# Two-layer transformer trunk: attention, spatial gating unit and squared-ReLU feed-forward block

A Trainium2 kernel in Tile, and a series of changes to it. Each change is traced through the code, then its result is given.

Weights stream from HBM in 512 KiB pieces, and ScalarE and VectorE split each piece into a float32r high part and a low part, so every product with a piece becomes three TensorE matmuls. The list `steps` holds one entry per piece, per `fast` group half or per `mark`; the main loop runs them in order, keeping loads, highs and lows a few pieces ahead, and the lists `due`, `behind` and `queue` place the other work at later values of `now[0]`. The feed-forward down-projection computes part of its columns with seven products per block, in `fast`, and adds the partial results in the DRAM tiles `far`, or in PSUM for six products of group 0, until `combine` and `turn_back` bring them into `x`. PSUM has four single-slot tags `acc0` to `acc3` and four `aux` slots, all of which are kept in `held` while the down-projection groups run. Semaphores follow the tracked tile accesses, and the order of calls in the code decides which tile of a tag gets a slot first.

## The inputs

The reference program's inputs, by name, type and shape:

~~~text
x: float32 [1, 256, 2048]
norm1_g: float32 [2, 2048]
w_in: float32 [2, 2048, 5120]
gmlp_ln_g: float32 [2, 8, 128]
gmlp_ln_b: float32 [2, 8, 128]
w_spatial: float32 [2, 8, 128, 128]
b_spatial: float32 [2, 8, 128]
w_out: float32 [2, 2048, 2048]
norm2_g: float32 [2, 2048]
w_up: float32 [2, 2048, 8192]
w_down: float32 [2, 8192, 2048]
final_g: float32 [2048]
~~~

## The kernel

This version passes the check below.

~~~python
import math
from contextlib import ExitStack
import concourse.bass as bass
import concourse.tile as tile
from concourse import mybir
from concourse._compat import with_exitstack
F32 = mybir.dt.float32
F32R = mybir.dt.float32r
I32 = mybir.dt.int32
AF = mybir.ActivationFunctionType
OP = mybir.AluOpType
AX = mybir.AxisListType
P = 128
D = 2048
S = 256
DEPTH = 2
KC = D // P
NH = 8
AW = NH * P
INW = 5 * AW
DFF = 4 * D
NORM_EPS = 1e-6
LN_EPS = 1e-5
SCALE = P ** -0.5
GC0 = math.sqrt(2.0 / math.pi)
GC1 = GC0 * 0.044715
MAGIC = float(0x5F3759DF)
BRANCHES = ((128, 1), (512, 4), (2048, 16))
NEG = -1.0e30
RAW_BUFS = 7
HI_BUFS = 6
LO_BUFS = 6
FRONT = ("cosR", "nr", "rv2", "rt2", "nhalf", "mx", "den")
BUDGET = 1.2
ORDER = {1: ((7, 10), (13, 14)), 6: ((11, 14), (1, 2), (6, 7)), 7: ((6, 9), (1, 2)), 8: ()}
FINAL = (7, 7, 6)
LAST = (4, 6, 8, 10, 0, 2, 12, 14)
USUAL = ((7, 9), (2, 3), (13, 14))
WARM = 11
HALVES = 5
D_SCORES, D_NORM, D_TURN, D_VALUES = 2, 1, 3, 2
def constants():
    import numpy as np
    half = P // 2
    inv = (10000.0 ** (-np.arange(half, dtype=np.float64) / half)).astype(np.float32)
    ang = (np.arange(S, dtype=np.float32)[:, None] * inv[None, :]).astype(np.float64)
    cos, sin = np.cos(ang).T, np.sin(ang).T
    cos = np.concatenate([cos, cos], 0)
    sin = np.concatenate([-sin, sin], 0)
    d = P + np.arange(P)[:, None] - np.arange(2 * P)[None, :]
    n = np.zeros(d.shape)
    for window, dilation in BRANCHES:
        n += (d >= 0) & (d <= window) & (d % dilation == 0)
    mask = np.where(n > 0, np.log(np.maximum(n, 1)), NEG)
    tri = np.triu(np.ones((P, P)))
    return np.concatenate([cos, sin, mask, tri, np.eye(P)], 1).astype(np.float32)
@with_exitstack
def trunk(ctx: ExitStack, tc: tile.TileContext, layout, xT, consts, gains, w, b_sp, w_sp, out):
    nc = tc.nc
    ctx.enter_context(tc.manual_schedule())
    cp = ctx.enter_context(tc.tile_pool(name="cp", bufs=1))
    wp = ctx.enter_context(tc.tile_pool(name="wp", bufs=1))
    fp = ctx.enter_context(tc.tile_pool(name="fp", bufs=1))
    hp = ctx.enter_context(tc.tile_pool(name="hp", bufs=1))
    tp = ctx.enter_context(tc.tile_pool(name="tp", bufs=1))
    dp = ctx.enter_context(tc.tile_pool(name="dp", bufs=1, space=bass.MemoryType.DRAM))
    pacc = ctx.enter_context(tc.tile_pool(name="pacc", bufs=1, space=bass.MemoryType.PSUM))
    paux = ctx.enter_context(tc.tile_pool(name="paux", bufs=4, space=bass.MemoryType.PSUM))
    vec, act, pe = nc.vector, nc.scalar, nc.tensor
    ARENA = {}
    for tag, size, copies in (("spb", 1024, 1), ("wsp", 1024, 1), ("vt", 2048, 1), ("k", 512, 2), ("tmpA", 1024, 1),
                              ("q", 512, 1), ("p1", 512, 1), ("p0", 256, 1), ("pt", 384, 2), ("tmpB", 1024, 1)):
        ARENA[tag] = [sum(a[1] * a[2] for a in ARENA.values()), size, copies, 0]
    FIRST = 4096
    shared = [None]
    ar = tp.tile([P, sum(a[1] * a[2] for a in ARENA.values()) - FIRST], F32, name="ar")
    inner_flat = ar[:, 0:2048]
    inner = inner_flat.rearrange("p (k t) -> p k t", k=NH)
    stage, stage_one = ar[:, 2048:3840], ar[:, 3840:4096]
    rest_sums = ar[:, 4096:5120].rearrange("p (k t) -> p k t", k=4)
    def new_shared(dtype):
        shared[0] = tp.tile([P, FIRST], dtype, name="shared", tag="shared", bufs=1)
    def t32(name, shape, bufs=1, tag=None):
        if (tag or name) in ARENA:
            a = ARENA[tag or name]
            o = a[0] + a[3] % a[2] * a[1]
            a[3] += 1
            t = shared[0][:, o:o + math.prod(shape)] if o < FIRST else ar[:, o - FIRST:o - FIRST + math.prod(shape)]
            return t if len(shape) == 1 else t.rearrange("p (a b) -> p a b", a=shape[0])
        pool = fp if (tag or name) in FRONT else tp
        return pool.tile([P, *shape], F32, name=name, tag=tag or name, bufs=bufs)
    bank_at = [0]
    def acc_bank(i=None, of=4):
        if i is None:
            i = bank_at[0] = (bank_at[0] + 1) % of
        return pacc.tile([P, 512], F32, name=f"acc{i}", tag=f"acc{i}")
    def aux_bank():
        return paux.tile([P, 512], F32, name="aux", tag="aux")
    class Sub:
        loads, frees = True, 1
        def __init__(self, *spec):
            self.i = len(layout)
            self.kc, self.n = spec[-2:]
            layout.append(spec)
        def load(self, parts):
            self.raw = wp.tile([P, 1024], F32, name="raw", tag="raw", bufs=RAW_BUFS)
            m = 1024 // parts
            for j in range(parts):
                nc.sync.dma_start(self.raw[:, j * m:(j + 1) * m], w[self.i][:, j * m:(j + 1) * m])
        def high(self, parts, between=None):
            self.h = wp.tile([P, 1024], F32R, name="hi", tag="hi", bufs=HI_BUFS)
            self.hi = self.h.rearrange("p (k n) -> p k n", n=self.n)
            m = 1024 // parts
            for j in range(parts):
                if between and j:
                    between()
                act.activation(self.h[:, j * m:(j + 1) * m], self.raw[:, j * m:(j + 1) * m], AF.Copy)
        def low(self, parts, between=None):
            lo = wp.tile([P, 1024], F32R, name="lo", tag="lo", bufs=LO_BUFS)
            self.lo = lo.rearrange("p (k n) -> p k n", n=self.n)
            m = 1024 // parts
            for j in range(parts):
                r = slice(j * m, (j + 1) * m)
                if between and j:
                    between()
                vec.tensor_tensor(lo[:, r], self.raw[:, r], self.h[:, r].bitcast(F32), op=OP.subtract)
    class Top(Sub):
        def high(self, parts):
            h = wp.tile([P, 1024], F32R, name="hi", tag="hi", bufs=HI_BUFS)
            self.hi = h[:, 0:512].rearrange("p (k n) -> p k n", k=2)
            act.activation(self.hi, self.left(), AF.Copy)
        def low(self, parts):
            lo = wp.tile([P, 1024], F32R, name="lo", tag="lo", bufs=LO_BUFS)
            self.lo = lo[:, 0:512].rearrange("p (k n) -> p k n", k=2)
            vec.tensor_tensor(self.lo, self.left(), self.hi.bitcast(F32), op=OP.subtract)
        def left(self):
            return self.raw.rearrange("p (k n) -> p k n", k=2)[:, :, 0:256]
        def right(self):
            return self.raw.rearrange("p (k n) -> p k n", k=2)[:, :, 256:512]
        frees = 0
    class Bottom(Sub):
        left, right, frees = Top.left, Top.right, 0
    class Sums(Sub):
        loads = False
        def __init__(self, top, bottom, second):
            self.top, self.bottom, self.second = top, bottom, second
            self.n = 512
        def high(self, parts):
            t, b = self.top, self.bottom
            self.raw = (b if self.second else t).raw
            if not self.second:
                vec.tensor_tensor(t.left(), t.right(), t.left(), op=OP.subtract)
                vec.tensor_tensor(t.right(), b.right(), t.right(), op=OP.subtract)
            Sub.high(self, 1)
            if not self.second:
                vec.tensor_tensor(b.right(), b.right(), t.left(), op=OP.subtract)
                vec.tensor_tensor(b.left(), b.right(), b.left(), op=OP.subtract)
    con = cp.tile([P, 1024], F32, name="con")
    cols = cp.tile([P, (2 * DEPTH + 1) * KC + 2 * DEPTH * NH], F32, name="cols")
    g_all = cols[:, 0:(2 * DEPTH + 1) * KC].rearrange("p (a b) -> p a b", b=KC)
    lnb = cols[:, (2 * DEPTH + 1) * KC:].rearrange("p (a b c) -> p a b c", a=DEPTH, b=2)
    cos, sin = con[:, 0:256], con[:, 256:512]
    mask, tri, ident = con[:, 512:768], con[:, 768:896], con[:, 896:1024]
    ones = cp.tile([P, P], F32, name="ones")
    x = cp.tile([P, KC, S], F32, name="x")
    hs = hp.tile([P, KC, 2, S], F32R, name="hs")
    warm = cp.tile([P, 2], F32, name="warm")
    queue, due, behind = [], [], []
    now = [0]
    def later(delay, cost, fn):
        queue.append((now[0] + delay, cost, fn))
    def soon(delay, fn):
        due.append((now[0] + delay, fn))
    def run_due(calls=due):
        for item in [i for i in calls if i[0] <= now[0]]:
            calls.remove(item)
            item[1]()
    def run_queue(budget):
        while queue and queue[0][0] <= now[0] and budget > 0:
            _, cost, fn = queue.pop(0)
            budget -= cost
            fn()
    def run_until(done):
        while not done():
            queue.pop(0)[2]()
    def flush():
        for calls in (due, behind):
            while calls:
                calls.pop(0)[1]()
        run_until(lambda: not queue)
    class Norm:
        def __init__(self, g):
            self.g = g
            self.acc = []
        def chunks(self, c):
            self.chunks_high(c)
            self.chunks_low(c)
        def chunks_high(self, c, n=2):
            for j in range(c, c + n):
                act.activation(hs[:, j, 0, :], x[:, j, :], AF.Copy, scale=g_all[:, self.g, j:j + 1])
        def chunks_low(self, c, n=2):
            for j in range(c, c + n):
                vec.scalar_tensor_tensor(hs[:, j, 1, :], x[:, j, :], g_all[:, self.g, j:j + 1],
                                         hs[:, j, 0, :].bitcast(F32), op0=OP.mult, op1=OP.subtract)
        def square(self, c, alone=False):
            sq = t32("nsq", [2, S], tag="cross", bufs=2) if self.acc else t32("nacc", [2, S])
            if alone:
                for j in range(2):
                    act.activation(sq[:, j, :], x[:, c + j, :], AF.Square)
            else:
                act.activation(sq, x[:, c:c + 2, :], AF.Square)
            if not self.acc or alone:
                self.acc.append(sq)
            else:
                vec.tensor_tensor(self.acc[0], self.acc[0], sq, op=OP.add)
        def gain(self, c):
            for j in range(c, c + 2):
                act.activation(x[:, j, :], x[:, j, :], AF.Copy, scale=g_all[:, self.g, j:j + 1])
        def factor(self, root=None):
            ps = aux_bank()
            parts = [a[:, j, :] for a in self.acc for j in range(2)]
            for n, a in enumerate(parts):
                for tt in range(2):
                    pe.matmul(ps[:, tt:tt + 1], lhsT=a[:, tt * P:(tt + 1) * P], rhs=ones[:, 0:1],
                              start=(n == 0 and tt == 0), stop=(n == len(parts) - 1), skip_group_check=True)
            self.r = t32("nr", [2])
            rsqrt(vec, self.r, ps[:, 0:2], 1.0 / D, NORM_EPS, [2], root)
        def spread(self, copy=True):
            self.ps = aux_bank()
            for tt in range(2):
                pe.matmul(self.ps[:, tt * P:(tt + 1) * P], lhsT=self.r[:, tt:tt + 1].to_broadcast([P, P]), rhs=ident,
                          start=(tt == 0), stop=True, skip_group_check=True)
            if not copy:
                return
            self.R = t32("nR", [S])
            act.activation(self.R, self.ps[:, 0:S], AF.Copy)
    def rsqrt(e, y, src, scale, eps, shape, root=None):
        tag = "x".join(map(str, shape))
        v = t32("rv", shape, tag=f"rv{tag}")
        t = t32("rt", shape, tag=f"rt{tag}")
        if root is not None:
            act.activation(y, src, AF.Sqrt, bias=root, scale=scale)
        vec.tensor_scalar(v, src, scale, eps, op0=OP.mult, op1=OP.add)
        if root is not None:
            vec.reciprocal(y, y)
        else:
            vec.tensor_scalar(t.bitcast(I32), v.bitcast(I32), 1, None, op0=OP.logical_shift_right)
            e.tensor_scalar(y.bitcast(I32), t.bitcast(I32), -1.0, MAGIC, op0=OP.mult, op1=OP.add)
        for _ in range(3 if root is None else 1):
            if e is vec:
                vec.scalar_tensor_tensor(t, y, -0.5, y, op0=OP.mult, op1=OP.mult)
                vec.tensor_tensor(t, t, v, op=OP.mult)
                vec.scalar_tensor_tensor(y, t, 1.5, y, op0=OP.add, op1=OP.mult)
                continue
            e.tensor_tensor(t, y, y, op=OP.mult)
            e.tensor_tensor(t, t, v, op=OP.mult)
            e.tensor_scalar(t, t, -0.5, 1.5, op0=OP.mult, op1=OP.add)
            e.tensor_tensor(y, y, t, op=OP.mult)
    steps = []
    left_over = []
    summed, sum_parts = [True], [None]
    def sums_ready():
        run_until(lambda: summed[0])
    def collect(fn, *args, **kw):
        n = len(steps)
        fn(*args, **kw)
        part = steps[n:]
        del steps[n:]
        return part
    def transposed(name, l, row0, nk, col0, ncols, moving, after, between=None, apart=False, of=4, cols=None):
        cols = cols or range(0, ncols, 256)
        order = [(c, k) for c in cols for k in range(0, nk, 4)]
        if between:
            h = nk // 8
            order[h:2 * h], order[2 * h:3 * h] = order[2 * h:3 * h], order[h:2 * h]
        accs = {}
        for n, (c, k0) in enumerate(order):
            if between and n == nk // 4:
                mark(between)
            wt = Sub(name, l, row0 + k0 * P, col0 + c, 4, 256)
            def mm(wt=wt, k0=k0, c=c):
                two = apart and c == cols[-1]
                if k0 == 0:
                    accs[c] = [acc_bank(of=of), acc_bank(of=of)] if two else acc_bank(of=of)
                ps = accs[c]
                for cb in range(2):
                    o = ps[cb][:, 0:S] if two else ps[:, cb * S:(cb + 1) * S]
                    for k in range(4):
                        if cb == 0 and k == 1 and left_over:
                            left_over.pop()()
                        xs = moving(k0 + k)
                        hi = wt.hi[:, k, cb * P:(cb + 1) * P]
                        last = k0 + k == nk - 1
                        pe.matmul(o, lhsT=hi, rhs=xs[:, 0, :], start=(k0 + k == 0 and (two or cb == 0)), stop=False,
                                  skip_group_check=True)
                        pe.matmul(o, lhsT=wt.lo[:, k, cb * P:(cb + 1) * P], rhs=xs[:, 0, :], start=False, stop=False,
                                  skip_group_check=True)
                        pe.matmul(o, lhsT=hi, rhs=xs[:, 1, :], start=False, stop=last, skip_group_check=True)
            steps.append((wt, mm, (lambda c=c: after(c, accs[c])) if k0 + 4 == nk else None))
    def fast(name, l, row0, col0, tiles, slots, fresh, last, done):
        o = []
        for p in range(2):
            top, bottom = (cls(name, l, row0 + (4 * h + 2 * p) * P, col0, 2, 512) for h, cls in enumerate((Top, Bottom)))
            upper, lower = Sums(top, bottom, False), Sums(top, bottom, True)
            def mm(p=p, top=top, bottom=bottom, upper=upper, lower=lower):
                if p == 0:
                    o.extend(slots())
                half = tiles[0][0]
                sums_ready()
                extra = sum_parts[0]
                left, right = slice(0, 256), slice(256, 512)
                def product(n, a, lower_rows, tt, b, cols):
                    for k in range(2):
                        xh, xl = (a[:, 4 * lower_rows + 2 * p + k, i, tt * P:(tt + 1) * P] for i in range(2))
                        hi, lo = b.hi[:, k, cols], b.lo[:, k, cols]
                        pe.matmul(o[n], lhsT=xh, rhs=hi, start=(p == 0 and k == 0 and n in fresh), stop=False,
                                  skip_group_check=True)
                        pe.matmul(o[n], lhsT=xh, rhs=lo, start=False, stop=False, skip_group_check=True)
                        pe.matmul(o[n], lhsT=xl, rhs=hi, start=False, stop=(n in last and p == 1 and k == 1),
                                  skip_group_check=True)
                for n, args in enumerate((
                        (half, 0, 0, top, left), (half, 1, 0, bottom, left), (extra, 1, 0, bottom, right),
                        (extra, 1, 1, upper, left), (extra, 0, 1, upper, right), (extra, 0, 0, lower, right))):
                    product(n, *args)
                left_over.append(lambda: product(6, half, 1, 1, lower, left))
            steps.append(((top, bottom, upper, lower), mm, (lambda: done(o)) if p and done else None))
    def natural(name, l, col0, ncols, after):
        for c in range(0, ncols, 512):
            acc = [None]
            for k0 in range(0, KC, 2):
                wt = Sub(name, l, k0 * P, col0 + c, 2, 512)
                def mm(wt=wt, k0=k0, acc=acc):
                    if k0 == 0:
                        acc[0] = [acc_bank(), acc_bank()]
                    for k in range(2):
                        for tt in range(2):
                            xh = hs[:, k0 + k, 0, tt * P:(tt + 1) * P]
                            xl = hs[:, k0 + k, 1, tt * P:(tt + 1) * P]
                            hi, lo = wt.hi[:, k, :], wt.lo[:, k, :]
                            ps = acc[0][tt]
                            pe.matmul(ps, lhsT=xh, rhs=hi, start=(k0 + k == 0), stop=False)
                            pe.matmul(ps, lhsT=xh, rhs=lo, start=False, stop=False)
                            pe.matmul(ps, lhsT=xl, rhs=hi, start=False, stop=(k0 + k == KC - 1))
                steps.append((wt, mm, (lambda c=c, acc=acc: after(c, acc[0])) if k0 + 2 == KC else None))
    def mark(fn):
        steps.append((None, fn, None))
    def from_hs(k):
        return hs[:, k, :, :]
    def from_tiles(tiles, n):
        return lambda k: tiles[k // n][0][:, k % n, :, :]
    def new_half(cell):
        cell[0] = tp.tile([P, NH, 2, S], F32R, name="half", tag="half", bufs=2)
    def gelu(z, u, then):
        act.activation(u, z, AF.Square)
        def inner():
            vec.scalar_tensor_tensor(u, u, GC0 / (4 * GC1), z, op0=OP.add, op1=OP.mult)
            act.activation(u, u, AF.Tanh, scale=8 * GC1)
            soon(1, outer)
        def outer():
            then(u, z)
        soon(1, inner)
    def pair(ps):
        return ps.rearrange("p (a b) -> p a b", a=2)
    def update(norm, c, ps, final, last):
        alone = last and final and c == KC - 2
        for j in range(2) if alone else [slice(0, 2)]:
            xj = x[:, c + j, :] if alone else x[:, c:c + 2, :]
            vec.tensor_tensor(xj, xj, ps[j][:, 0:S] if alone else pair(ps)[:, j, :], op=OP.add)
        if final:
            if not last:
                norm.chunks(c)
            norm.square(c, alone)
            if last:
                norm.gain(c)
    def layer(l, n1, n2, n3, last):
        par = {}
        def start():
            if l == 0:
                nc.scalar.dma_start(con, consts)
            new_shared(F32)
            sb = t32("spb", [NH, P])
            nc.scalar.dma_start(sb, bass.AP(tensor=b_sp.tensor, offset=b_sp.offset + l * AW,
                                            ap=[[0, P], [P, NH], [1, P]]))
            ws = t32("wsp", [NH, P])
            nc.scalar.dma_start(ws, w_sp[l])
            par["spb"], par["wsp"] = sb, ws
            nc.gpsimd.tensor_tensor(ws, ws, tri[:, None, :].to_broadcast([P, NH, P]), op=OP.mult)
            par["vt"] = t32("vt", [2, AW])
            par["heads"] = par["normed"] = 0
        def shift():
            for i in range(2):
                ps = aux_bank()
                pe.matmul(ps, lhsT=ones, rhs=par["wsp"][:, 4 * i:4 * i + 4, :].rearrange("p a b -> p (a b)"),
                          start=True, stop=True)
                for g in range(4 * i, 4 * i + 4):
                    sb = par["spb"][:, g, :]
                    vec.scalar_tensor_tensor(sb, ps[:, (g - 4 * i) * P:(g - 4 * i + 1) * P], lnb[:, l, 1, g:g + 1], sb,
                                             op0=OP.mult, op1=OP.add)
        if l:
            mark(start)
        mix_a, mix_g = [None], [None]
        qk = {}
        turned = []
        def after_v(c, ps):
            if l == 0 and c == 0:
                soon(7, lambda: values_in(c, ps))
            else:
                values_in(c, ps)
        def values_in(c, ps):
            for tt in range(2):
                act.activation(par["vt"][:, tt, c:c + 512], ps[tt], AF.Copy, scale=n1.r[:, tt:tt + 1])
        def rope():
            n1.spread()
            n1.cos, n1.sin = t32("cosR", [S]), t32("sinR", [S])
            vec.tensor_tensor(n1.cos, cos, n1.ps[:, 0:S], op=OP.mult)
            vec.tensor_tensor(n1.sin, sin, n1.ps[:, 0:S], op=OP.mult)
            n1.half = t32("nhalf", [2])
            vec.tensor_scalar(n1.half, n1.r, 0.5, None, op0=OP.mult)
        def after_qk(name, j, ps):
            o = t32(name, [2, S], bufs=2 if name == "k" else 1)
            ps = pair(ps)
            sw = t32("sw", [2, S], bufs=1, tag="tmpA")
            h = P // 2
            act.activation(sw[0:h], ps[h:P], AF.Copy)
            act.activation(sw[h:P], ps[0:h], AF.Copy)
            vec.tensor_tensor(o, ps, n1.cos[:, None, :].to_broadcast([P, 2, S]), op=OP.mult)
            vec.tensor_tensor(sw, sw, n1.sin[:, None, :].to_broadcast([P, 2, S]), op=OP.mult)
            vec.tensor_tensor(o, o, sw, op=OP.add)
            qk[name] = o
            if name == "q":
                q, k = qk["q"], qk["k"]
                later(D_SCORES, 3.0, lambda: scores(j, q, k))
        def scores(j, q, k):
            if turned:
                values(*turned.pop())
            else:
                spare = aux_bank()
                for h in range(2):
                    pe.matmul(spare[:, h * P:(h + 1) * P], lhsT=ones, rhs=ident, start=(h == 0), stop=True,
                              skip_group_check=True)
            s1, s0 = aux_bank(), aux_bank()
            for h in range(2):
                pe.matmul(s1[:, h * S:(h + 1) * S], lhsT=q[:, h, P:S], rhs=k[:, h, :], start=(h == 0), stop=True,
                          skip_group_check=True)
            for h in range(2):
                pe.matmul(s0[:, h * P:(h + 1) * P], lhsT=q[:, h, 0:P], rhs=k[:, h, 0:P], start=(h == 0), stop=True,
                          skip_group_check=True)
            p1, p0 = t32("p1", [2, S], bufs=1), t32("p0", [2, P], bufs=1)
            m = t32("mx", [2, 2])
            den = t32("den", [2, 2])
            for n, (s, p, w) in enumerate(((s1, p1, S), (s0, p0, P))):
                vec.scalar_tensor_tensor(p, s[:, 0:2 * w].rearrange("p (a b) -> p a b", a=2), SCALE,
                                         mask[:, None, 2 * P - w:].to_broadcast([P, 2, w]), op0=OP.mult, op1=OP.add)
                vec.tensor_reduce(m[:, n, :], p, axis=AX.X, op=OP.max, negate=True)
                for h in range(2):
                    act.activation(p[:, h, :], p[:, h, :], AF.Exp, bias=m[:, n, h:h + 1],
                                   accum_out=den[:, n, h:h + 1])
            later(D_NORM, 1.5, lambda: normalise(j, p1, p0, den))
        def normalise(j, p1, p0, den):
            vec.reciprocal(den, den)
            for n, p in enumerate((p1, p0)):
                for h in range(2):
                    act.activation(p[:, h, :], p[:, h, :], AF.Copy, scale=den[:, n, h:h + 1])
            later(D_TURN, 0.5, lambda: turn(j, p1, p0))
        def turn(j, p1, p0):
            pts = []
            for h in range(2):
                ps = aux_bank()
                for n, src in enumerate((p0[:, h, :], p1[:, h, 0:P], p1[:, h, P:S])):
                    pe.transpose(ps[:, n * P:(n + 1) * P], src, ident)
                pt = t32("pt", [3 * P], bufs=2)
                act.activation(pt, ps[:, 0:3 * P], AF.Copy)
                pts.append(pt)
            turned.append((j, pts))
            if j == 3:
                later(D_VALUES, 1.0, lambda: values(*turned.pop()))
        def values(j, pts):
            ps = aux_bank()
            vt = par["vt"]
            for h in range(2):
                c = (2 * j + h) * P
                pe.matmul(ps[:, h * S:(h + 1) * S], lhsT=vt[:, 0, c:c + P], rhs=pts[h][:, 0:S], start=(h == 0),
                          stop=False, skip_group_check=True)
                pe.matmul(ps[:, h * S + P:(h + 1) * S], lhsT=vt[:, 1, c:c + P], rhs=pts[h][:, S:3 * P], start=False,
                          stop=True, skip_group_check=True)
            if mix_a[0] is None:
                new_half(mix_a)
            to_half(mix_a[0], 2 * j, ps.rearrange("p (a b) -> p a b", a=2))
            par["heads"] += 1
        def to_half(t, c, src, wait=False):
            act.activation(t[:, c:c + 2, 0, :], src, AF.Copy)
            def low():
                vec.tensor_tensor(t[:, c:c + 2, 1, :], src, t[:, c:c + 2, 0, :].bitcast(F32), op=OP.subtract)
            if wait:
                behind.append((now[0] + 1, low))
            else:
                low()
        def after_gv(c, ps):
            z, u = t32("gz", [2, 512], tag="tmpB"), t32("gu", [2, 512], tag="tmpA")
            for tt in range(2):
                act.activation(z[:, tt, :], ps[tt], AF.Copy, scale=n1.half[:, tt:tt + 1])
            def then(u, z):
                run_until(lambda: par["heads"] == 4)
                if c == 0:
                    par["y"] = t32("gy", [2, AW], tag="vt")
                    par["mv"] = t32("mv", [2, NH, 2])
                vec.scalar_tensor_tensor(par["y"][:, :, c:c + 512], u, 1.0, z, op0=OP.add, op1=OP.mult)
                later(1, 1.5, lambda: stats(c // P))
            gelu(z, u, then)
        def stats(g0):
            y, mv = par["y"], par["mv"]
            st = t32("bst", [2, 4, 6])
            for tt in range(2):
                for g in range(4):
                    vec.bn_stats(st[:, tt, g, :], y[:, tt, (g0 + g) * P:(g0 + g + 1) * P])
            for tt in range(2):
                for g in range(4):
                    vec.bn_aggr(mv[:, tt, g0 + g, :], st[:, tt, g, :])
            later(0, 1.0, lambda: layer_norm(g0))
        def layer_norm(g0):
            y, mv = par["y"], par["mv"]
            r = t32("lr", [2, 4])
            rsqrt(nc.gpsimd, r, mv[:, :, g0:g0 + 4, 1], 1.0, LN_EPS, [2, 4])
            for g in range(4):
                for tt in range(2):
                    yg = y[:, tt, (g0 + g) * P:(g0 + g + 1) * P]
                    nc.gpsimd.tensor_scalar(yg, yg, mv[:, tt, g0 + g, 0:1], r[:, tt, g:g + 1],
                                            op0=OP.subtract, op1=OP.mult)
            par["normed"] += 4
        def spatial(g0):
            run_until(lambda: par["normed"] > g0)
            ps = aux_bank()
            for h in range(2):
                for c in range(2):
                    pe.matmul(ps[:, (2 * h + c) * P:(2 * h + c + 1) * P],
                              lhsT=par["y"][:, c, (g0 + h) * P:(g0 + h + 1) * P],
                              rhs=par["wsp"][:, g0 + h, :], start=(h == 0 and c == 0), stop=True, skip_group_check=True)
            return ps
        def after_gu(c, ps):
            z, u = t32("uz", [2, S], tag="tmpB"), t32("ug", [2, S], tag="tmpA")
            vec.scalar_tensor_tensor(z, pair(ps), 0.5, n1.R[:, None, :].to_broadcast([P, 2, S]), op0=OP.mult, op1=OP.mult)
            def then(u, z):
                ps = spatial(c // P)
                vec.scalar_tensor_tensor(u, u, 1.0, z, op0=OP.add, op1=OP.mult)
                soon(1, lambda: gate(c // P, u, ps))
            gelu(z, u, then)
        def gate(g0, u, ps):
            sp = t32("sp", [2, S], tag="cross", bufs=2)
            for h in range(2):
                g = g0 + h
                vec.scalar_tensor_tensor(sp[:, h, :].rearrange("p (a b) -> p a b", a=2),
                                         ps[:, h * S:(h + 1) * S].rearrange("p (a b) -> p a b", a=2),
                                         lnb[:, l, 0, g:g + 1],
                                         par["spb"][:, g, None, :].to_broadcast([P, 2, P]),
                                         op0=OP.mult, op1=OP.add)
            vec.tensor_tensor(u, u, sp, op=OP.mult)
            if mix_g[0] is None:
                new_half(mix_g)
            to_half(mix_g[0], g0, u)
        base = len(steps)
        natural("w_in", l, 2 * AW, AW, after_v)
        d = 0
        if l == 0:
            d = 9
            for i in range(KC // 4):
                hook(base + 6 + i, lambda i=i: (n1.square(4 * i), n1.square(4 * i + 2)))
            hook(base + 4, start)
        hook(base + d + 3, n1.factor)
        hook(base + d + 6, rope)
        hook(base + d + 8, shift)
        for j in range(4):
            transposed("w_in", l, 0, KC, AW + j * 256, 256, from_hs, lambda c, ps, j=j: after_qk("k", j, ps))
            transposed("w_in", l, 0, KC, j * 256, 256, from_hs, lambda c, ps, j=j: after_qk("q", j, ps))
        natural("w_in", l, 4 * AW, AW, after_gv)
        transposed("w_in", l, 0, KC, 3 * AW, AW, from_hs, after_gu)
        both = from_tiles([mix_a, mix_g], NH)
        transposed("w_out", l, 0, KC, 0, D, both, lambda c, ps: update(n2, c // P, ps, True, False), between=flush)
        hid = [[None] for _ in range(8)]
        def wide(t):
            return t[:, None, :].to_broadcast([P, 2, S])
        def squared():
            n2.spread()
            n2.r2, n2.R2 = t32("nr2", [2]), t32("nR2", [S])
            act.activation(n2.r2, n2.r, AF.Square)
            act.activation(n2.R2, n2.R, AF.Square)
        def after_down(e, c, ps):
            if e == 8:
                update(n3, c, ps, True, last)
            elif c < 12:
                vec.tensor_tensor(pair(ps), pair(ps), wide(n2.R2), op=OP.mult)
                update(n3, c, ps, False, last)
            elif e == 1:
                act.activation(rest_sums[:, c - 12:c - 10, :], pair(ps), AF.Copy)
            else:
                y = rest_sums[:, c - 12:c - 10, :]
                vec.tensor_tensor(y, y, pair(ps), op=OP.add)
        def rest_in(c):
            y = rest_sums[:, c - 12:c - 10, :]
            vec.tensor_tensor(y, y, wide(n2.R2), op=OP.mult)
            vec.tensor_tensor(x[:, c:c + 2, :], x[:, c:c + 2, :], y, op=OP.add)
        def after_up(e):
            def f(c, ps):
                if hid[e][0] is None:
                    new_half(hid[e])
                z = inner[:, c // P:c // P + 2, :]
                if e < 7:
                    act.activation(z, pair(ps), AF.Relu)
                else:
                    vec.scalar_tensor_tensor(z, pair(ps), 0.0, wide(n2.R), op0=OP.max, op1=OP.mult)
                act.activation(z, z, AF.Square)
                to_half(hid[e][0], c // P, z, True)
                if c == 768:
                    summed[0] = False
                    if e == 0:
                        new_shared(F32R)
                        sum_parts[0] = shared[0].rearrange("p (k h t) -> p k h t", k=NH, h=2)
                    later(1, 1.5, sums)
            return f
        def sums():
            a11, a12, a21, a22 = (inner[:, 4 * k:4 * k + 4, t * P:(t + 1) * P] for t in range(2) for k in range(2))
            vec.tensor_tensor(a22, a21, a22, op=OP.add)
            vec.tensor_tensor(a21, a11, a21, op=OP.subtract)
            vec.tensor_tensor(a11, a22, a11, op=OP.subtract)
            vec.tensor_tensor(a12, a12, a11, op=OP.subtract)
            def parts(k):
                to_half(sum_parts[0], k, inner[:, k:k + 2, :])
                summed[0] = k == 6
            for k in range(0, 8, 2):
                later(0, 0.6, lambda k=k: parts(k))
        def combine(place, c, banks, o=None):
            d1, d2, d3, d5, d7, d6, d4 = (place[:, 256 * n:256 * (n + 1)] for n in range(7))
            p1, p2, p3, p5, p7, p6, p4 = o or (d1, d2, d3, d5, d7, d6, d4)
            if o:
                act.activation(d1, p1, AF.Copy)
            vec.tensor_tensor(d2, d1, p2, op=OP.add)
            vec.tensor_tensor(d6, d1, p6, op=OP.add)
            vec.tensor_tensor(d7, d6, p7, op=OP.add)
            vec.tensor_tensor(d6, d6, p5, op=OP.add)
            vec.tensor_tensor(d3, d6, p3, op=OP.add)
            vec.tensor_tensor(d4, d7, d4, op=OP.subtract)
            if o:
                vec.tensor_tensor(d4, d4, p4, op=OP.subtract)
            vec.tensor_tensor(d7, d7, p5, op=OP.add)
            def scale():
                for tt, out in enumerate(((d2, d3), (d4, d7))):
                    for d in out:
                        act.activation(d, d, AF.Copy, scale=n2.r2[:, tt:tt + 1])
            soon(3, scale)
            wait = 6 if o else 7
            soon(wait, lambda: turn_back(c, d2, d4, banks[0]))
            soon(wait + (1 if o else 2), lambda: turn_back(c + 2, d3, d7, banks[1]))
        def turn_back(c, first, second, bank):
            ps = bank()
            for j in range(2):
                for tt, src in enumerate((first, second)):
                    o = j * S + tt * P
                    pe.transpose(ps[:, o:o + P], src[:, j * P:(j + 1) * P], ident)
            soon(1, lambda: update(n3, c, ps, False, last))
        def halves(bank):
            return [bank[:, 0:256], bank[:, 256:512]]
        held = []
        def sevenths():
            if not held:
                held.extend(h for _ in range(4) for h in halves(aux_bank()))
            return held[6:8]
        def slots_first():
            seventh = sevenths()[1]
            return held[0:6] + [seventh]
        def slots_other(g, banks):
            seventh = sevenths()[g - 1]
            banks[:] = [acc_bank(2), acc_bank(3), acc_bank(1 - bank_at[0])]
            return [h for b in banks for h in halves(b)] + [seventh]
        far = [dp.tile([P, 256 if g == 0 else 7 * 256], F32, name=f"far{l}{g}") for g in range(3)]
        def put(e, g, r):
            src = stage[:, r] if g else stage_one
            nc.gpsimd.dma_start(far[g][:, r], src, **({} if e == max(g, 1) else {"accum_op": OP.add}))
        def seventh_out(e, o):
            act.activation(stage_one, o[6], AF.Copy)
            put(e, 0, slice(0, 256))
        def first_done(e):
            def f(o):
                if e < 7:
                    soon(5, lambda: seventh_out(e, o))
                else:
                    soon(10, lambda: nc.gpsimd.dma_start(stage[:, 1536:1792], far[0]))
                    soon(14, lambda: combine(stage, 0, [aux_bank] * 2, o))
                    for i, c in enumerate((12, 14)):
                        soon(17 + 2 * i, lambda c=c: rest_in(c))
            return f
        def other_done(e, g, banks):
            here = [lambda i=i: acc_bank(i) for i in (2, 3)]
            def rest(o):
                act.activation(stage[:, 1536:1792], o[6], AF.Copy)
                for i in range(4):
                    soon(2 * i, lambda r=slice(512 * i, min(512 * (i + 1), 1792)): move(r))
                if e == FINAL[g]:
                    soon(9, lambda: combine(stage, 4 * g, here))
            def move(r):
                if e < FINAL[g]:
                    put(e, g, r)
                else:
                    nc.gpsimd.dma_start(stage[:, r], far[g][:, r], accum_op=OP.add)
            def f(o):
                for i in (2, 0, 1):
                    act.activation(stage[:, 512 * i:512 * (i + 1)], banks[i], AF.Copy)
                soon(5, lambda: rest(o))
            return f
        base = len(steps)
        for e in range(9):
            up, down, quick = [], [], []
            if e == 8:
                mark(lambda: bank_at.__setitem__(0, 1))
            if e < 8:
                up = collect(transposed, "w_up", l, 0, KC, e * 1024, 1024, from_hs, after_up(e), of=2)
            if e:
                w = 512 * len(ORDER.get(e, USUAL))
                hidden = [hid[e - 1]]
                down = collect(transposed, "w_down", l, (e - 1) * 1024, 8, w, D - w, from_tiles(hidden, NH),
                               lambda c, ps, e=e, w=w: after_down(e, (c + w) // P, ps),
                               apart=last and e == 8, of=2 if e < 8 else 4,
                               cols=None if e < 8 else [c * P for c in LAST])
                for g, at in enumerate(ORDER.get(e, USUAL)):
                    banks = []
                    quick += zip(at, collect(fast, "w_down", l, (e - 1) * 1024, 512 * g, hidden,
                                             (lambda g=g, banks=banks: slots_other(g, banks)) if g else slots_first,
                                             (0, 2, 4, 6) if g or e == 1 else (6,), range(7) if g or e == 7 else (6,),
                                             other_done(e, g, banks) if g else first_done(e)))
            quick = dict(quick)
            for i, one in enumerate(up + down):
                if i in quick:
                    steps.append(quick[i])
                steps.append(one)
        if last:
            hook(base + 4, lambda: act.activation(warm[:, 0:1], ones[:, 0:1], AF.Sqrt))
        hook(base + 1, n2.factor)
        hook(base + 2, squared)
    hooks = {}
    def hook(i, fn):
        hooks.setdefault(i, []).append(fn)
    norms = [Norm(i) for i in range(2 * DEPTH + 1)]
    for l in range(DEPTH):
        layer(l, norms[2 * l], norms[2 * l + 1], norms[2 * l + 2], l == DEPTH - 1)
    subs = [u for wt, _, _ in steps if wt is not None for u in (wt if isinstance(wt, tuple) else (wt,))]
    n_load, n_high, n_low, n_raw = [0], [0], [0], [0]
    xv = xT.rearrange("(k p) t -> p k t", p=P)
    def load_more():
        while n_load[0] < len(subs):
            if not subs[n_load[0]].loads:
                n_load[0] += 1
                continue
            if n_raw[0] == RAW_BUFS:
                return
            c = 2 * n_load[0]
            if 0 < c < KC:
                nc.sync.dma_start(x[:, c:c + 2, :], xv[:, c:c + 2, :])
            subs[n_load[0]].load(2 if n_load[0] < HALVES else 1)
            n_load[0] += 1
            n_raw[0] += 1
    def high_to(n, parts=1):
        while n_high[0] < min(n, len(subs)):
            if not subs[n_high[0]].loads:
                low_to(n_high[0] - subs[n_high[0]].second)
            subs[n_high[0]].high(parts)
            n_high[0] += 1
    def low_to(n, parts=1):
        while n_low[0] < min(n, len(subs)):
            subs[n_low[0]].low(parts)
            n_raw[0] -= subs[n_low[0]].frees
            n_low[0] += 1
    nc.scalar.dma_start(x[:, 0:1, :], xv[:, 0:1, :])
    nc.scalar.dma_start(cols, gains)
    nc.scalar.dma_start(x[:, 1:2, :], xv[:, 1:2, :])
    vec.memset(ones, 1.0)
    vec.memset(warm[:, 1:2], NORM_EPS)
    act.activation(warm[:, 0:1], ones[:, 0:1], AF.Tanh)
    spare = aux_bank()
    for _ in range(WARM):
        pe.matmul(spare[:, 0:P], lhsT=ones, rhs=ones, start=True, stop=True)
    load_more()
    for i in range(2):
        one = i == 0
        subs[i].high(2, lambda: norms[0].chunks_high(2 * i, 2 - one))
        subs[i].low(2, lambda: norms[0].chunks_low(2 * i, 2 - one))
        if one:
            norms[0].chunks_high(1, 1)
            norms[0].chunks_low(1, 1)
    n_high[0] = n_low[0] = 2
    n_raw[0] -= 2
    done = 0
    for n, (wt, mm, after) in enumerate(steps):
        now[0] = done
        if wt is None:
            mm()
        else:
            ahead = min(2 + max(done - 10, 0) // 2, LO_BUFS - 2)
            if done + 2 < KC // 2:
                norms[0].chunks(2 * done + 4)
            high_to(min(done + 2 + ahead, HALVES), 2)
            high_to(done + 2 + ahead)
            run_due()
            low_to(min(done + 1 + ahead, HALVES), 2)
            low_to(done + 1 + ahead)
            run_due(behind)
            load_more()
            mm()
            done += len(wt) if isinstance(wt, tuple) else 1
            if after is not None:
                after()
        for fn in hooks.get(n, []):
            fn()
        run_queue(BUDGET)
    flush()
    n = norms[-1]
    n.factor(warm[:, 1:2])
    n.spread(copy=False)
    ov = out.rearrange("(k p) t -> p k t", p=P)
    for c, w in [(0, 1), (1, 1)] + [(c, 2) for c in range(2, KC, 2)]:
        r = slice(c, c + w)
        vec.tensor_tensor(x[:, r, :], x[:, r, :], n.ps[:, None, 0:S].to_broadcast([P, w, S]), op=OP.mult)
        nc.sync.dma_start(ov[:, r, :], x[:, r, :])
def kernel(x, norm1_g, w_in, gmlp_ln_g, gmlp_ln_b, w_spatial, b_spatial, w_out, norm2_g, w_up, w_down, final_g):
    import numpy as np
    import concourse.bacc as bacc
    from concourse.bass_utils import run_bass_kernel_spmd
    a = {k: np.asarray(v) for k, v in locals().items() if k not in ("np", "bacc", "run_bass_kernel_spmd")}
    gains = np.stack([v for l in range(DEPTH) for v in (a["norm1_g"][l], a["norm2_g"][l])] + [a["final_g"]])
    norm = np.stack([a["gmlp_ln_g"], a["gmlp_ln_b"]], 1)
    arrays = {
        "xT": a["x"][0].T,
        "consts": constants(),
        "gains": np.concatenate([gains.reshape(-1, P).T, norm.reshape(-1, P).T], 1),
        "b_sp": a["b_spatial"],
        "w_sp": a["w_spatial"].transpose(0, 3, 1, 2),
    }
    arrays = {f"in_{k}": np.ascontiguousarray(v) for k, v in arrays.items()}
    nc = bacc.Bacc("TRN2", target_bir_lowering=False, num_devices=1)
    def dram(k, shape, kind="ExternalInput"):
        return nc.dram_tensor(k, shape, F32, kind=kind).ap()
    ap = {k: dram(k, v.shape) for k, v in arrays.items()}
    count = sum(a[k].size for k in ("w_in", "w_out", "w_up", "w_down")) // (P * 1024)
    layout = []
    with tile.TileContext(nc) as tc:
        trunk(tc, layout, ap["in_xT"], ap["in_consts"], ap["in_gains"], dram("in_w", (count, P, 1024)),
              ap["in_b_sp"], ap["in_w_sp"], dram("out", (D, S), "ExternalOutput"))
    w = np.empty((count, P, 1024), np.float32)
    for i, (k, l, r0, c0, kc, n) in enumerate(layout):
        w[i].reshape(P, kc, n)[:] = a[k][l, r0:r0 + kc * P, c0:c0 + n].reshape(kc, P, n).transpose(1, 0, 2)
    arrays["in_w"] = w
    r = run_bass_kernel_spmd(nc, [arrays], core_ids=[0])
    return np.ascontiguousarray(r.results[0]["out"].T)[None]
~~~

## The check

Each version is built for the chip and then run in the instruction-level simulator with its race detector on. The run must end, and the outputs must be finite and agree with the reference within bounds. A version can fail by a data race (a PSUM bank conflict among them), a semaphore race, a deadlock, NaN or inf, wrong values, a read of memory that it has not written, or a refusal by the build. The simulator fills memory that was never written with NaN and refuses most reads of bytes that still belong to an earlier tile. Tile gives a tile its slot at its first write; tiles of one tag take their slots in the order in which the code first writes them, while other ready work may be reordered; a deadlock over slots is found when the kernel is built.

## Change 1, to the kernel above

~~~diff
--- before.py
+++ after.py
@@ -32,12 +32,13 @@
 LO_BUFS = 6
 FRONT = ("cosR", "nr", "rv2", "rt2", "nhalf", "mx", "den")
 BUDGET = 1.2
-ORDER = {1: ((7, 10), (13, 14)), 6: ((11, 14), (1, 2), (6, 7)), 7: ((6, 9), (1, 2)), 8: ()}
+ORDER = {1: ((7, 10), (13, 14)), 6: ((12, 15), (2, 3), (7, 8)), 7: ((7, 10), (2, 3)), 8: ()}
 FINAL = (7, 7, 6)
 LAST = (4, 6, 8, 10, 0, 2, 12, 14)
 USUAL = ((7, 9), (2, 3), (13, 14))
 WARM = 11
 HALVES = 5
+BEHIND, BETWEEN = 3, 2
 D_SCORES, D_NORM, D_TURN, D_VALUES = 2, 1, 3, 2
 def constants():
     import numpy as np
@@ -192,6 +193,7 @@
         def __init__(self, g):
             self.g = g
             self.acc = []
+            self.folded = False
         def chunks(self, c):
             self.chunks_high(c)
             self.chunks_low(c)
@@ -216,9 +218,13 @@
         def gain(self, c):
             for j in range(c, c + 2):
                 act.activation(x[:, j, :], x[:, j, :], AF.Copy, scale=g_all[:, self.g, j:j + 1])
+        def fold(self):
+            a, = self.acc
+            vec.tensor_tensor(a[:, 0, :], a[:, 0, :], a[:, 1, :], op=OP.add)
+            self.folded = True
         def factor(self, root=None):
             ps = aux_bank()
-            parts = [a[:, j, :] for a in self.acc for j in range(2)]
+            parts = [a[:, j, :] for a in self.acc for j in range(1 if self.folded else 2)]
             for n, a in enumerate(parts):
                 for tt in range(2):
                     pe.matmul(ps[:, tt:tt + 1], lhsT=a[:, tt * P:(tt + 1) * P], rhs=ones[:, 0:1],
@@ -286,16 +292,16 @@
                 for cb in range(2):
                     o = ps[cb][:, 0:S] if two else ps[:, cb * S:(cb + 1) * S]
                     for k in range(4):
-                        if cb == 0 and k == 1 and left_over:
-                            left_over.pop()()
                         xs = moving(k0 + k)
-                        hi = wt.hi[:, k, cb * P:(cb + 1) * P]
-                        last = k0 + k == nk - 1
-                        pe.matmul(o, lhsT=hi, rhs=xs[:, 0, :], start=(k0 + k == 0 and (two or cb == 0)), stop=False,
-                                  skip_group_check=True)
-                        pe.matmul(o, lhsT=wt.lo[:, k, cb * P:(cb + 1) * P], rhs=xs[:, 0, :], start=False, stop=False,
-                                  skip_group_check=True)
-                        pe.matmul(o, lhsT=hi, rhs=xs[:, 1, :], start=False, stop=last, skip_group_check=True)
+                        hi, lo = (t[:, k, cb * P:(cb + 1) * P] for t in (wt.hi, wt.lo))
+                        first, last = k0 + k == 0 and (two or cb == 0), k0 + k == nk - 1
+                        for j, (lhs, rhs) in enumerate(((hi, 0), (lo, 0), (hi, 1))):
+                            if left_over and 3 * k + j == BETWEEN:
+                                for call in left_over:
+                                    call()
+                                left_over.clear()
+                            pe.matmul(o, lhsT=lhs, rhs=xs[:, rhs, :], start=(first and j == 0), stop=(last and j == 2),
+                                      skip_group_check=True)
             steps.append((wt, mm, (lambda c=c: after(c, accs[c])) if k0 + 4 == nk else None))
     def fast(name, l, row0, col0, tiles, slots, fresh, last, done):
         o = []
@@ -433,11 +439,6 @@
         def scores(j, q, k):
             if turned:
                 values(*turned.pop())
-            else:
-                spare = aux_bank()
-                for h in range(2):
-                    pe.matmul(spare[:, h * P:(h + 1) * P], lhsT=ones, rhs=ident, start=(h == 0), stop=True,
-                              skip_group_check=True)
             s1, s0 = aux_bank(), aux_bank()
             for h in range(2):
                 pe.matmul(s1[:, h * S:(h + 1) * S], lhsT=q[:, h, P:S], rhs=k[:, h, :], start=(h == 0), stop=True,
@@ -565,6 +566,7 @@
             for i in range(KC // 4):
                 hook(base + 6 + i, lambda i=i: (n1.square(4 * i), n1.square(4 * i + 2)))
             hook(base + 4, start)
+        hook(base + d + 2, n1.fold)
         hook(base + d + 3, n1.factor)
         hook(base + d + 6, rope)
         hook(base + d + 8, shift)
@@ -668,7 +670,7 @@
             return held[0:6] + [seventh]
         def slots_other(g, banks):
             seventh = sevenths()[g - 1]
-            banks[:] = [acc_bank(2), acc_bank(3), acc_bank(1 - bank_at[0])]
+            banks[:] = [acc_bank(1 - bank_at[0]), acc_bank(2), acc_bank(3)]
             return [h for b in banks for h in halves(b)] + [seventh]
         far = [dp.tile([P, 256 if g == 0 else 7 * 256], F32, name=f"far{l}{g}") for g in range(3)]
         def put(e, g, r):
@@ -683,7 +685,7 @@
                     soon(5, lambda: seventh_out(e, o))
                 else:
                     soon(10, lambda: nc.gpsimd.dma_start(stage[:, 1536:1792], far[0]))
-                    soon(14, lambda: combine(stage, 0, [aux_bank] * 2, o))
+                    soon(15, lambda: combine(stage, 0, [aux_bank] * 2, o))
                     for i, c in enumerate((12, 14)):
                         soon(17 + 2 * i, lambda c=c: rest_in(c))
             return f
@@ -701,7 +703,7 @@
                 else:
                     nc.gpsimd.dma_start(stage[:, r], far[g][:, r], accum_op=OP.add)
             def f(o):
-                for i in (2, 0, 1):
+                for i in range(3):
                     act.activation(stage[:, 512 * i:512 * (i + 1)], banks[i], AF.Copy)
                 soon(5, lambda: rest(o))
             return f
@@ -732,6 +734,7 @@
                 steps.append(one)
         if last:
             hook(base + 4, lambda: act.activation(warm[:, 0:1], ones[:, 0:1], AF.Sqrt))
+        hook(base, n2.fold)
         hook(base + 1, n2.factor)
         hook(base + 2, squared)
     hooks = {}
~~~

The diff moves several `ORDER` positions, issues the left-over product at `BETWEEN`, adds `fold` before `factor`, drops the spare matmuls in `scores`, and reorders the banks in `slots_other`. Two things are to be checked: whether `fold` runs after every `square` has been added to a single `acc` tile, and whether `turn_back` is done with `acc2`, `acc3` and `stage` before the next group takes them.

In layer 0 the eight `n1.square` calls sit on hooks `base + 6` to `base + 9`; `n1.fold` sits on `base + d + 2`, which is `base + 11`, and `factor` on `base + 12`. Layer 1 gets its squares from layer 0's `e == 8` updates, and `n2` from the `w_out` updates, all in steps before `base`. In these updates `alone` is false, so `acc` holds one tile, `a, = self.acc` unpacks it, and `factor` then sums the folded half alone. The final norm keeps `folded` false and both halves.

`now[0]` rises by 1 per `transposed` step and by 4 per `fast` step. Counted from the first step of `e == 6`, group 2 ends at 20, `rest` runs at 25, `combine` at 34, `turn_back` at 41 and 43, and their updates at 42 and 44. Group 1 of `e == 7` calls `slots_other` at 46 and writes `stage` at 51. Its own `combine` runs at 65, its last `turn_back` at 74 and update at 75. Group 0 loads `stage` at 76, and `acc2` is next taken at 84. Every reader precedes the next owner.

Verdict: it passes the check.

Result: the version passed the check.

## Change 2, on top of change 1

~~~diff
--- before.py
+++ after.py
@@ -32,7 +32,7 @@
 LO_BUFS = 6
 FRONT = ("cosR", "nr", "rv2", "rt2", "nhalf", "mx", "den")
 BUDGET = 1.2
-ORDER = {1: ((7, 10), (13, 14)), 6: ((12, 15), (2, 3), (7, 8)), 7: ((7, 10), (2, 3)), 8: ()}
+ORDER = {1: ((7, 10), (13, 14)), 6: ((12, 15), (2, 3), (9, 10)), 7: ((7, 10), (2, 3)), 8: ()}
 FINAL = (7, 7, 6)
 LAST = (4, 6, 8, 10, 0, 2, 12, 14)
 USUAL = ((7, 9), (2, 3), (13, 14))
@@ -193,7 +193,6 @@
         def __init__(self, g):
             self.g = g
             self.acc = []
-            self.folded = False
         def chunks(self, c):
             self.chunks_high(c)
             self.chunks_low(c)
@@ -218,13 +217,9 @@
         def gain(self, c):
             for j in range(c, c + 2):
                 act.activation(x[:, j, :], x[:, j, :], AF.Copy, scale=g_all[:, self.g, j:j + 1])
-        def fold(self):
-            a, = self.acc
-            vec.tensor_tensor(a[:, 0, :], a[:, 0, :], a[:, 1, :], op=OP.add)
-            self.folded = True
         def factor(self, root=None):
             ps = aux_bank()
-            parts = [a[:, j, :] for a in self.acc for j in range(1 if self.folded else 2)]
+            parts = [a[:, j, :] for a in self.acc for j in range(2)]
             for n, a in enumerate(parts):
                 for tt in range(2):
                     pe.matmul(ps[:, tt:tt + 1], lhsT=a[:, tt * P:(tt + 1) * P], rhs=ones[:, 0:1],
@@ -315,20 +310,23 @@
                 sums_ready()
                 extra = sum_parts[0]
                 left, right = slice(0, 256), slice(256, 512)
+                calls = []
                 def product(n, a, lower_rows, tt, b, cols):
                     for k in range(2):
                         xh, xl = (a[:, 4 * lower_rows + 2 * p + k, i, tt * P:(tt + 1) * P] for i in range(2))
                         hi, lo = b.hi[:, k, cols], b.lo[:, k, cols]
-                        pe.matmul(o[n], lhsT=xh, rhs=hi, start=(p == 0 and k == 0 and n in fresh), stop=False,
-                                  skip_group_check=True)
-                        pe.matmul(o[n], lhsT=xh, rhs=lo, start=False, stop=False, skip_group_check=True)
-                        pe.matmul(o[n], lhsT=xl, rhs=hi, start=False, stop=(n in last and p == 1 and k == 1),
-                                  skip_group_check=True)
+                        for j, (lhs, rhs) in enumerate(((xh, hi), (xh, lo), (xl, hi))):
+                            calls.append(lambda k=k, j=j, lhs=lhs, rhs=rhs: pe.matmul(
+                                o[n], lhsT=lhs, rhs=rhs, start=(p == 0 and k == 0 and j == 0 and n in fresh),
+                                stop=(n in last and p == 1 and k == 1 and j == 2), skip_group_check=True))
                 for n, args in enumerate((
                         (half, 0, 0, top, left), (half, 1, 0, bottom, left), (extra, 1, 0, bottom, right),
-                        (extra, 1, 1, upper, left), (extra, 0, 1, upper, right), (extra, 0, 0, lower, right))):
+                        (extra, 1, 1, upper, left), (extra, 0, 1, upper, right), (extra, 0, 0, lower, right),
+                        (half, 1, 1, lower, left))):
                     product(n, *args)
-                left_over.append(lambda: product(6, half, 1, 1, lower, left))
+                for call in calls[:-BEHIND]:
+                    call()
+                left_over.extend(calls[-BEHIND:])
             steps.append(((top, bottom, upper, lower), mm, (lambda: done(o)) if p and done else None))
     def natural(name, l, col0, ncols, after):
         for c in range(0, ncols, 512):
@@ -439,6 +437,11 @@
         def scores(j, q, k):
             if turned:
                 values(*turned.pop())
+            else:
+                spare = aux_bank()
+                for h in range(2):
+                    pe.matmul(spare[:, h * P:(h + 1) * P], lhsT=ones, rhs=ident, start=(h == 0), stop=True,
+                              skip_group_check=True)
             s1, s0 = aux_bank(), aux_bank()
             for h in range(2):
                 pe.matmul(s1[:, h * S:(h + 1) * S], lhsT=q[:, h, P:S], rhs=k[:, h, :], start=(h == 0), stop=True,
@@ -566,7 +569,6 @@
             for i in range(KC // 4):
                 hook(base + 6 + i, lambda i=i: (n1.square(4 * i), n1.square(4 * i + 2)))
             hook(base + 4, start)
-        hook(base + d + 2, n1.fold)
         hook(base + d + 3, n1.factor)
         hook(base + d + 6, rope)
         hook(base + d + 8, shift)
@@ -670,7 +672,7 @@
             return held[0:6] + [seventh]
         def slots_other(g, banks):
             seventh = sevenths()[g - 1]
-            banks[:] = [acc_bank(1 - bank_at[0]), acc_bank(2), acc_bank(3)]
+            banks[:] = [acc_bank(2), acc_bank(3), acc_bank(1 - bank_at[0])]
             return [h for b in banks for h in halves(b)] + [seventh]
         far = [dp.tile([P, 256 if g == 0 else 7 * 256], F32, name=f"far{l}{g}") for g in range(3)]
         def put(e, g, r):
@@ -703,7 +705,7 @@
                 else:
                     nc.gpsimd.dma_start(stage[:, r], far[g][:, r], accum_op=OP.add)
             def f(o):
-                for i in range(3):
+                for i in (2, 0, 1):
                     act.activation(stage[:, 512 * i:512 * (i + 1)], banks[i], AF.Copy)
                 soon(5, lambda: rest(o))
             return f
@@ -734,7 +736,6 @@
                 steps.append(one)
         if last:
             hook(base + 4, lambda: act.activation(warm[:, 0:1], ones[:, 0:1], AF.Sqrt))
-        hook(base, n2.fold)
         hook(base + 1, n2.factor)
         hook(base + 2, squared)
     hooks = {}
~~~

The diff removes `fold`, restores the spare matmuls and the old bank order, moves one `ORDER[6]` pair to (9, 10), and defers only the last `BEHIND` matmuls of each `fast` step. Two things are to be checked: whether the deferred calls reach `o[6]` before it is copied, and whether the `turn_back` calls from `e == 6` use `acc2` and `acc3` without interleaving with the next `slots_other` group.

`calls` holds 7 × 2 × 3 = 42 matmuls, and the last `BEHIND` = 3, all on `o[6]`, go to `left_over`. The `transposed` step that follows issues them at `now[0]` + 4; `seventh_out` and `rest` copy `o[6]` from `soon(5, ...)`. The copy follows them.

Count `now[0]` from the start of `e == 6`. Group 2 at (9, 10) ends at 22 and `rest` runs at 27. `combine`, due at 36, runs at 39, because the `fast` step at 35 adds 4. `turn_back(c, ...)` then falls due at 46, in group 1's first `fast` step of `e == 7`. It takes `acc2` (`bufs=1`), and that step's `slots_other` asks for a second `acc2`. The first tile's reader, `update`, comes in step 50.

Step 50 calls `high_to` before `run_due`. Pieces 46 to 51 hold all six `hi` slots until matmuls behind the waiting one run, so piece 52's high waits. The `low_to` for `upper` puts piece 52's low on VectorE, a strict FIFO by the Trainium skill's "PSUM — Partial Sum Buffer", ahead of `update`. The circle closes. The second `turn_back` also wants the group's `acc3`, but its transposes queue behind the waiting matmul.

Verdict: it deadlocks.

Result: the version deadlocked.

~~~text
DeadlockException: Deadlock detected!
Tile acc2_10662 (needed by I-10665, InstMatmult from kernel.py::319) is waiting for a slot of tag 'acc2' (without tag= or offset=, a tile's tag is its name) of pool 'pacc' (bufs=1); all of that tag's slots are held by acc2_10653.
Tile hi_10704 (needed by I-10705, InstActivation from kernel.py::118) is waiting for a slot of tag 'hi' (without tag= or offset=, a tile's tag is its name) of pool 'wp' (bufs=6); all of that tag's slots are held by hi_10485, hi_10520, hi_10561, hi_10590, hi_10621, hi_10651.
Tile raw_10730 (needed by I-10731, InstDMACopy from kernel.py::110) is waiting for a slot of tag 'raw' (without tag= or offset=, a tile's tag is its name) of pool 'wp' (bufs=7); all of that tag's slots are held by raw_10413, raw_10415, raw_10454, raw_10489, raw_10594, raw_10625, raw_10660.
[cut]
~~~

## Change 3, on top of change 1

~~~diff
--- before.py
+++ after.py
@@ -32,13 +32,13 @@
 LO_BUFS = 6
 FRONT = ("cosR", "nr", "rv2", "rt2", "nhalf", "mx", "den")
 BUDGET = 1.2
-ORDER = {1: ((7, 10), (13, 14)), 6: ((12, 15), (2, 3), (7, 8)), 7: ((7, 10), (2, 3)), 8: ()}
+ORDER = {1: ((7, 10), (13, 14)), 6: ((11, 14), (1, 2), (6, 7)), 7: ((6, 9), (1, 2)), 8: ()}
 FINAL = (7, 7, 6)
 LAST = (4, 6, 8, 10, 0, 2, 12, 14)
 USUAL = ((7, 9), (2, 3), (13, 14))
 WARM = 11
 HALVES = 5
-BEHIND, BETWEEN = 3, 2
+BEHIND, BETWEEN = 2, 1
 D_SCORES, D_NORM, D_TURN, D_VALUES = 2, 1, 3, 2
 def constants():
     import numpy as np
@@ -611,15 +611,17 @@
                     vec.scalar_tensor_tensor(z, pair(ps), 0.0, wide(n2.R), op0=OP.max, op1=OP.mult)
                 act.activation(z, z, AF.Square)
                 to_half(hid[e][0], c // P, z, True)
+                if e == 0 and c == 512:
+                    new_shared(F32R)
+                    sum_parts[0] = shared[0].rearrange("p (k h t) -> p k h t", k=NH, h=2)
+                    later(1, 1.0, lambda: sums([0]))
                 if c == 768:
                     summed[0] = False
-                    if e == 0:
-                        new_shared(F32R)
-                        sum_parts[0] = shared[0].rearrange("p (k h t) -> p k h t", k=NH, h=2)
-                    later(1, 1.5, sums)
+                    later(1, 1.5, lambda: sums([0, 1] if e else [1]))
             return f
-        def sums():
-            a11, a12, a21, a22 = (inner[:, 4 * k:4 * k + 4, t * P:(t + 1) * P] for t in range(2) for k in range(2))
+        def sums(ps):
+            n, i = 2 * len(ps), 2 * ps[0]
+            a11, a12, a21, a22 = (inner[:, 4 * k + i:4 * k + i + n, t * P:(t + 1) * P] for t in range(2) for k in range(2))
             vec.tensor_tensor(a22, a21, a22, op=OP.add)
             vec.tensor_tensor(a21, a11, a21, op=OP.subtract)
             vec.tensor_tensor(a11, a22, a11, op=OP.subtract)
@@ -628,7 +630,8 @@
                 to_half(sum_parts[0], k, inner[:, k:k + 2, :])
                 summed[0] = k == 6
             for k in range(0, 8, 2):
-                later(0, 0.6, lambda k=k: parts(k))
+                if k % 4 // 2 in ps:
+                    later(0, 0.6, lambda k=k: parts(k))
         def combine(place, c, banks, o=None):
             d1, d2, d3, d5, d7, d6, d4 = (place[:, 256 * n:256 * (n + 1)] for n in range(7))
             p1, p2, p3, p5, p7, p6, p4 = o or (d1, d2, d3, d5, d7, d6, d4)
@@ -675,7 +678,7 @@
         far = [dp.tile([P, 256 if g == 0 else 7 * 256], F32, name=f"far{l}{g}") for g in range(3)]
         def put(e, g, r):
             src = stage[:, r] if g else stage_one
-            nc.gpsimd.dma_start(far[g][:, r], src, **({} if e == max(g, 1) else {"accum_op": OP.add}))
+            nc.gpsimd.dma_start(far[g][:, r], src, **({} if e == 1 else {"accum_op": OP.add}))
         def seventh_out(e, o):
             act.activation(stage_one, o[6], AF.Copy)
             put(e, 0, slice(0, 256))
@@ -713,7 +716,8 @@
             if e == 8:
                 mark(lambda: bank_at.__setitem__(0, 1))
             if e < 8:
-                up = collect(transposed, "w_up", l, 0, KC, e * 1024, 1024, from_hs, after_up(e), of=2)
+                up = collect(transposed, "w_up", l, 0, KC, e * 1024, 1024, from_hs, after_up(e), of=2,
+                             cols=None if e else (0, 512, 256, 768))
             if e:
                 w = 512 * len(ORDER.get(e, USUAL))
                 hidden = [hid[e - 1]]
~~~

The diff restores earlier `ORDER` positions, reorders the first up-projection's columns so `sums` can run in two halves, changes `BETWEEN` and `BEHIND`, and makes `put` overwrite only at `e == 1`. Two things are to be checked: whether `sums([0])` touches only `inner` chunks already written and already read by their `low`, and whether each `far` tile's first `put` is a plain write.

At `e == 0` the columns run in the order (0, 512, 256, 768). `sums([0])` has `n` = 2 and `i` = 0, so it takes `inner[:, 0:2]` and `inner[:, 4:6]`, the chunks that `after_up` wrote at `c` = 0 and `c` = 512. Their `low` calls enter `behind` for `now[0]` + 1, and `sums` enters `queue` for `now[0]` + 1. Within a step `run_due(behind)` precedes `run_queue(BUDGET)`, so both lows are issued on VectorE before the in-place sums. That place holds.

`ORDER[1]` is `((7, 10), (13, 14))`, two groups, so `e == 1` serves `far[0]` and `far[1]`. Group 2 starts at `e == 2`, where `USUAL` lists three pairs. There 2 < `FINAL[2]` = 6, so `move` calls `put(2, 2, r)`; `e == 1` is false, and the first write to `far[2]` carries `accum_op`.

By the Trainium skill's "DMA: Bandwidth & Descriptors", an accumulating DMA reads its destination and writes it later. Here it reads the NaN fill of fresh DRAM, so all 512 columns of the first slice become NaN on 128 partitions. On a chip the add would take whatever that memory held, so the fault is real there too.

Verdict: it produces NaN or inf.

Result: the version produced NaN or inf.

~~~text
NonfiniteError: far02_89 has 65536 nan elements, 100%
~~~
